# A change to a kernel

A Trainium2 kernel in raw Bass. Each change is traced through the code before it is run; then its result is given, and at the end why.

## The inputs

From the reference program:

~~~python
D_MODEL = 1024
BATCH = 1
SEQ = 512
DEPTH = 1
EPS = 1e-6
SSM_EXPAND = 2
D_INNER = SSM_EXPAND * D_MODEL
SSM_HEAD_DIM = 64
N_SSM_HEADS = D_INNER // SSM_HEAD_DIM
N_SSM_GROUPS = 4
D_STATE = 128
SSM_CONV = 4
SSM_CHUNK = 128
CONV_DIM = D_INNER + 2 * N_SSM_GROUPS * D_STATE
D_SC = D_MODEL
SC_CONV = 3
N_ATT_HEADS = 16
ATT_HEAD_DIM = 64
ATT_V_DIM = 64
Q_LORA = 384
KV_LORA = 256
N_IDX_HEADS = 8
D_IDX = 64
TOPK_MAX = 256
Q_BLOCK = 128
ATT_SCALE = ATT_HEAD_DIM ** -0.5
IDX_SCALE = (N_IDX_HEADS * D_IDX) ** -0.5
N_EXPERT_GROUPS = 4
EXPERTS_PER_GROUP = 4
N_EXPERTS = N_EXPERT_GROUPS * EXPERTS_PER_GROUP
D_EXPERT = 512
TOP_K_EXPERTS = 2
SPLIT_SIZES = (D_INNER, CONV_DIM, N_SSM_HEADS,
               D_SC, D_SC, D_SC,
               Q_LORA, KV_LORA, D_IDX, N_IDX_HEADS,
               D_MODEL, D_MODEL, D_MODEL)
SPLIT_POINTS = tuple(int(v) for v in np.cumsum(SPLIT_SIZES)[:-1])
N_IN = int(sum(SPLIT_SIZES))
F32 = jnp.float32
~~~

The reference program's inputs, by name, type and shape:

~~~text
x: float32 [1, 512, 1024]
norm1_g: float32 [1, 1024]
w_in: float32 [1, 1024, 12008]
ssm_conv_w: float32 [1, 4, 3072]
ssm_conv_b: float32 [1, 3072]
ssm_dt_bias: float32 [1, 32]
ssm_a_log: float32 [1, 32]
ssm_d: float32 [1, 32]
ssm_norm_g: float32 [1, 2048]
ssm_w_out: float32 [1, 2048, 1024]
sc_conv_w: float32 [1, 3, 1024]
sc_w_out: float32 [1, 1024, 1024]
att_q_norm_g: float32 [1, 384]
att_kv_norm_g: float32 [1, 256]
idx_k_norm_g: float32 [1, 64]
att_w_uq: float32 [1, 384, 16, 64]
idx_w_q: float32 [1, 384, 8, 64]
att_w_uk: float32 [1, 16, 64, 256]
att_w_uv: float32 [1, 16, 256, 64]
att_w_out: float32 [1, 1024, 1024]
mix_w_out: float32 [1, 1024, 1024]
norm2_g: float32 [1, 1024]
moe_w_group: float32 [1, 1024, 4]
moe_b_group: float32 [1, 4]
moe_w_expert: float32 [1, 1024, 16]
moe_b_expert: float32 [1, 16]
moe_w_gate: float32 [1, 16, 1024, 512]
moe_w_up: float32 [1, 16, 1024, 512]
moe_w_down: float32 [1, 16, 512, 1024]
final_norm_g: float32 [1024]
~~~

## The kernel

This version passes the check below. Parts that the changes do not touch are left out, as marked.

~~~python
from contextlib import ExitStack
import numpy as np
# ... lines 3 to 8 stand in the diff
P = 128
D = 1024
S = 512
KT = D // P
TT = S // P
EPS = 1e-6
D_INNER = 2048
# ... lines 16 to 22 left out
QT = Q_LORA // P
KV_LORA = 256
RT = KV_LORA // P
D_IDX = 64
# ... lines 27 to 33 left out
UNSEEN = -1e38
TAKEN = -3e38
EXPERTS = 16
# ... lines 37 to 42 stand in the diff
C_SC = C_KG + 1
C_CONV = C_SC + KT * SC_TAPS
C_NG = C_CONV + GROUPS * 6 * (TAPS + 1)
C_G2 = C_NG + D_INNER // P
NCOL = C_G2 + KT
# ... lines 48 to 52 left out
NROW = R_RB + EG + EXPERTS
class Marks:
    def __init__(self, eng, sem):
        self.eng, self.sem, self.n, self.base = eng, sem, 0, 0
    def mark(self, ins):
        ins.then_inc(self.sem, 1)
        self.n += 1
    def settle(self):
        self.eng.wait_ge(self.sem, self.base + self.n)
    def loop(self, i, per):
        self.before, self.per = self.n, per
        self.base, self.n = i * per + self.n, 0
    def end(self, reps):
        assert self.n == self.per, (self.n, self.per)
        self.base, self.n = 0, self.before + reps * self.per
def build(nc, t, debug=None):
    with ExitStack() as ctx:
        def sb(name, shape):
            return ctx.enter_context(nc.sbuf_tensor(name, shape, F32))
        sems = {}
        def sem(name):
            if name not in sems:
                sems[name] = ctx.enter_context(nc.semaphore(name))
            return sems[name]
        hT = sb("hT", [P, KT, S])
        gatedT = sb("gatedT", [P, KT, S])
        oT = sb("oT", [P, KT, S])
        WA = sb("WA", [P, 4096])
        WB = sb("WB", [P, 4096])
        WC = sb("WC", [P, 4096])
        WD = sb("WD", [P, 4096])
        arena = sb("arena", [P, 21504])
        cols = sb("cols", [P, NCOL])
        rows = sb("rows", [P, NROW])
        ident = sb("ident", [P, P])
        tri_le = sb("tri_le", [P, P])
        tri_gt = sb("tri_gt", [P, P])
        ones = sb("ones", [P, P])
        small = sb("small", [P, 256])
        dt_sb = sb("dt_sb", [P, TT, SSM_HEADS])
# ... lines 93 to 98 stand in the diff
            if len(shape) == 2:
                ap = ap.rearrange("p (a b) -> p a b", a=shape[0])
            if len(shape) == 3:
                ap = ap.rearrange("p (a b c) -> p a b c", a=shape[0], b=shape[1])
            return ap, at + n
        cqT, at = part(0, QT, S)
        kvn, at = part(at, TT, KV_LORA)
        kvnT, at = part(at, RT, S)
        kidxT, at = part(at, S)
        bias, at_att = part(at, P * (1 + 2 + 3 + 4))
        BIAS_AT = [0, P, 3 * P, 6 * P]
        x_sb, at = part(at_att, TT, D)
        kvraw, at = part(at, TT, KVC)
        qraw, at = part(at, TT, Q_LORA)
        kdup, at = part(at, TT, 2 * D_IDX)
        qiT, at = part(at, 4, S)
        relu, at = part(at, 2, S)
        sc_u, at = part(at, S + SC_TAPS - 1)
        sc_v, at = part(at, S)
        sc_w, at = part(at, S)
        assert at <= 21504
        qlatT, at = part(at_att, HQ * RT, S)
        probs, at = part(at, 4, S)
        PT, at = part(at, 2, TT, HQ * P)
# ... lines 123 to 128 left out
        ynT, at_local = part(0, D_INNER // P, S)
        xsT, at = part(at_local, 6, S)
        conv, at = part(at, 2, S)
        xdt, at = part(at, TT, S)
        xend, at = part(at, 2, S)
        y, at = part(at, TT, S)
        decay, at = part(at, 2, 4, P)
        da_tri, at = part(at, 2, 4, P)
        mix_m, at = part(at, 4, 4, P)
# ... lines 138 to 146 left out
        mergedT, at = part(at_local, KT, S)
        sig, at = part(at, 3, S)
        branch, at = part(at, 2, S)
        x2, at_moe = part(at, TT, D)
        w_merge = WA[:].rearrange("p (k n) -> p k n", k=32)
        w_gates = WB[:, 0:3072].rearrange("p (k j n) -> p k j n", k=KT, j=3)
# ... lines 153 to 170 stand in the diff
        wa_kv = WA[:, 0:KT * KVC].rearrange("p (k n) -> p k n", k=KT)
        wb_q = WB[:, 0:KT * Q_LORA].rearrange("p (k n) -> p k n", k=KT)
        wc_dt = WC[:, 0:KT * SSM_HEADS].rearrange("p (k n) -> p k n", k=KT)
        wd_idx = WD[:, 0:QT * 512].rearrange("p (k n) -> p k n", k=QT)
        w_sc = [w[:, 0:KT * 3 * P].rearrange("p (k j n) -> p k j n", k=KT, j=3) for w in (WA, WB)]
        ms = small[:, 0:4]
        rstd = small[:, 4:8]
        ms2 = small[:, 8:20]
        rstd2 = small[:, 20:32]
        m8 = small[:, 32:40]
        widx = small[:, 40:72].rearrange("p (t h) -> p t h", t=TT)
        powm = small[:, 72:84]
# ... lines 183 to 186 left out
        m16 = small[:, 100:104]
        r16 = small[:, 104:108]
# ... lines 189 to 191 left out
        def _(sp):
            sp.dma_start(x_sb, t["x"].rearrange("t p d -> p t d")).then_inc(sem("x_loaded"), 16)
            sp.dma_start(cols[:], t["cols"]).then_inc(sem("params_loaded"), 16)
            sp.dma_start(rows[:], t["rows"].broadcast_to([P, NROW])).then_inc(sem("params_loaded"), 16)
# ... lines 196 to 217 left out
            def load_group(g, first=False):
                if not first:
                    sp.wait_ge(sem("conv_in"), g * 6 - 2)
                sp.dma_start(WA[:], t["w_ssm_x"][g]).then_inc(sem("w_ssm_x_loaded"), 16)
                if not first:
                    sp.wait_ge(sem("conv_in"), g * 6)
                sp.dma_start(WB[:, 0:2048], t["w_ssm_bc"][g]).then_inc(sem("w_ssm_bc_loaded"), 16)
# ... lines 225 to 228 left out
                sp.dma_start(WC[:], t["w_z"][g]).then_inc(sem("w_z_loaded"), 16)
# ... lines 230 to 234 left out
            sp.dma_start(WA[:], t["w_merge"][0]).then_inc(sem("w_merge_loaded"), 16)
            sp.dma_start(WB[:, 0:3072], t["w_gates"][0]).then_inc(sem("w_gates_loaded"), 16)
            sp.wait_ge(sem("pair_done"), 12 * GROUPS - 8)
# ... lines 238 to 264 stand in the diff
            sp.wait_ge(sem("out_stored"), 16 * TT)
            if debug:
                debug(sp, sem, dict(oT=oT, ynT=ynT, x2=x2, hT=hT, cqT=cqT, kvn=kvn, kvnT=kvnT, kidxT=kidxT, bias=bias, gatedT=gatedT, dt_sb=dt_sb, ex_sb=ex_sb))
        @block.gpsimd
        def _(pool):
            def tri(ap, op, base, mult, step):
# ... lines 271 to 276 stand in the diff
            tri(ident[:], ALU.is_equal, 0, 1, -1)
            tri(tri_le[:], ALU.is_ge, 0, -1, 1)
            tri(tri_gt[:], ALU.is_gt, 0, 1, -1)
            pool.memset(bias[:, 0:P], 0.0).then_inc(sem("bias_zero"), 1)
            pool.wait_ge(sem("bias_zero"), 1)
            pool.affine_select(out=bias[:, 0:P], in_=bias[:, 0:P], compare_op=ALU.is_ge, fill=-BIG, base=0,
# ... lines 283 to 290 stand in the diff
                pool.affine_select(out=dg, in_=dg, compare_op=ALU.is_ge, fill=UNSEEN, base=0,
                                   pattern=[[-1, P]], channel_multiplier=1).then_inc(sem("score_hidden"), 1)
            own = Marks(pool, sem("pool_sc"))
            for u in range(2):
                pool.sem_inc(sem(f"sc_gated{u}"), 1)
            with pool.Fori(0, KT // 2) as i:
                own.loop(i, 2 * 7)
                for u in range(2):
# ... lines 299 to 314 left out
                    pool.tensor_copy(gatedT[:, 2 * i + u, :], sc_w).then_inc(sem(f"sc_gated{u}"), 1)
                own.end(KT // 2)
            with pool.Fori(0, GROUPS) as g:
# ... lines 318 to 324 left out
                for c in range(TT):
                    if c < TT - 1:
# ... lines 327 to 329 left out
                        ex = ex_sb[:, 1, c, bass.ds(g * GH, GH)].unsqueeze(2).to_broadcast([P, GH, HEAD])
                        pool.tensor_tensor(heads(xend[:, c % 2]), heads(xdt[:, c]), ex, ALU.mult).then_inc(sem("xend_ready"), 1)
                        triangle(2 * c + 2)
# ... lines 333 to 342 stand in the diff
            for k in range(KT):
                if k == 0:
# ... lines 345 to 348 left out
            for n, (w, cn, ready) in enumerate((
                    (wa_kv, KVC, "w_kv_loaded"), (wb_q, Q_LORA, "w_q_loaded"), (wc_dt, SSM_HEADS, "w_dt_loaded"))):
                pe.wait_ge(sem(ready), 16)
# ... lines 352 to 363 left out
            for j in range(QT + RT + 1):
# ... lines 365 to 367 left out
                for c in range(TT):
                    src = (qraw[:, c, j * P:(j + 1) * P] if j < QT else
# ... lines 370 to 386 left out
            for b in range(1, TT):
                for h in range(IDX_HEADS):
                    if n >= 2:
                        pe.wait_ge(sem("dots_taken"), n - 1)
                    half = slice(64 * (h % 2), 64 * (h % 2) + 64)
# ... lines 392 to 405 left out
            with pe.Fori(0, TT) as hg:
# ... lines 407 to 409 left out
                def half(h):
# ... lines 411 to 470 left out
                        pe.wait_ge(sem("y_taken"), g * 4 + j + 1)
# ... lines 472 to 531 left out
            pe.wait_ge(sem("y_taken"), 4 * GROUPS + 4)
            for u in range(2):
                pe.wait_ge(sem(f"sc_gated{u}"), KT // 2 + 1)
            with pe.Fori(0, KT) as n:
# ... lines 536 to 542 left out
                for j in range(3):
# ... lines 544 to 546 left out
                    ins.then_inc(sem("gate_done"), 1)
            pe.wait_ge(sem("w_mix_loaded"), 32)
            pe.wait_ge(sem("merged"), KT + 1)
            for b in range(8):
                c, half = b // 2, b % 2
# ... lines 552 to 554 left out
            pe.wait_ge(sem("h2_ready"), TT)
# ... lines 556 to 560 left out
            pe.wait_ge(sem("w_router_loaded"), 16)
            for c in range(TT):
                for k in range(KT):
# ... lines 564 to 588 stand in the diff
            for k in range(KT):
                act.wait_ge(sem("x_turned"), k + 1)
                act.activation(hT[:, k, :], psum[k][:], ACT.Copy, scale=cols[:, C_G1 + k:C_G1 + k + 1]).then_inc(sem("hT_ready"), 1)
            for c in range(TT):
                act.wait_ge(sem("kq_projected"), c + 1)
                act.activation(kvraw[:, c, :], psum[c][:, 0:KVC], ACT.Copy).then_inc(sem("kv_taken"), 1)
            for c in range(TT):
                act.wait_ge(sem("kq_projected"), TT + c + 1)
                act.activation(qraw[:, c, :], psum[4 + c][:, 0:Q_LORA], ACT.Copy).then_inc(sem("q_taken"), 1)
            act.wait_ge(sem("dtabs_ready"), 1)
            act.activation(da_sb[:], da_sb[:], ACT.Exp, scale=-1.0).then_inc(sem("dtexp_ready"), 1)
            act.activation(rows[:, R_ALOG:R_ALOG + SSM_HEADS], rows[:, R_ALOG:R_ALOG + SSM_HEADS], ACT.Exp).then_inc(sem("dtexp_ready"), 1)
            for j in range(QT + RT + 1):
                act.wait_ge(sem("latents_turned"), j + 1)
                src = psum[4 + j % 4][:]
# ... lines 604 to 668 left out
            act.sem_inc(sem("y_taken"), 4)
# ... lines 670 to 673 left out
            with act.Fori(0, GROUPS) as g:
                for j in range(6):
                    act.wait_ge(sem("conv_out"), g * 6 + j + 1)
                    act.activation(xsT[:, j, :], conv[:, j % 2], ACT.Silu,
                                   bias=cols[:, bass.ds(C_CONV + TAPS + g * 30 + j * 5, 1)]).then_inc(sem("conv_ready"), 1)
                for c in range(TT):
                    act.wait_ge(sem("pair_done"), g * 12 + c + 1)
                    act.activation(sz[:, c, :], psum[6 + c % 2][:], ACT.Silu).then_inc(sem("pair_taken"), 1)
                act.wait_ge(sem("b_turned"), g + 1)
                act.activation(b_tok, psum[4][:], ACT.Copy).then_inc(sem("btok_ready"), 1)
# ... lines 684 to 687 left out
                for j in range(4):
                    act.wait_ge(sem("y_turned"), g * 4 + j + 1)
                    act.activation(ynT[:, bass.ds(g * 4 + j, 1), :].rearrange("p o s -> p (o s)"), psum[j][:], ACT.Copy,
                                   scale=cols[:, bass.ds(C_NG + g * 4 + j, 1)]).then_inc(sem("y_taken"), 1)
            act.sem_inc(sem("gate_taken"), 3)
            with act.Fori(0, KT) as n:
                for j in range(3):
                    act.wait_ge(sem("gate_done"), n * 3 + j + 1)
                    act.wait_ge(sem("branch_taken"), n * 3 + j + 1)
                    act.activation(sig[:, j, :], psum[3 + j][:], ACT.Sigmoid).then_inc(sem("gate_taken"), 1)
            for k in range(KT):
                act.wait_ge(sem("h2_turned"), k + 1)
                act.activation(h2T[:, k, :], psum[k][:], ACT.Copy, scale=cols[:, C_G2 + k:C_G2 + k + 1]).then_inc(sem("h2T_ready"), 1)
            act.wait_ge(sem("rt_in"), 1)
# ... lines 702 to 715 stand in the diff
                own.settle()
            dve.tensor_scalar(ms, ms, 1.0 / D, EPS, ALU.mult, ALU.add).then_inc(sem("ms_ready"), 1)
            dve.wait_ge(sem("rstd_ready"), 1)
            for c in range(TT):
                dve.tensor_scalar(x_sb[:, c, :], x_sb[:, c, :], rstd[:, c:c + 1], None, ALU.mult).then_inc(sem("xn_ready"), 1)
# ... lines 721 to 729 left out
            for c in range(TT):
                own.mark(dve.tensor_tensor_reduce(sq[:, 0:Q_LORA], qraw[:, c, :], qraw[:, c, :], 1.0, 0.0, ALU.mult, ALU.add, ms2[:, c:c + 1]))
# ... lines 732 to 738 stand in the diff
                dve.wait_ge(sem("kq_projected"), 2 * TT + c + 1)
                own.mark(dve.tensor_tensor(dt_sb[:, c, :], psum[c][:, 0:SSM_HEADS], dtb, ALU.add))
            own.settle()
# ... lines 742 to 748 stand in the diff
                                                  in1=rows[:, R_KVG:R_KVG + KV_LORA], op0=ALU.mult, op1=ALU.mult))
                for u in range(2):
                    own.mark(dve.tensor_scalar(kdup[:, c, u * D_IDX:(u + 1) * D_IDX], kvraw[:, c, KV_LORA:KV_LORA + D_IDX],
                                               rstd2[:, 8 + c:9 + c], None, ALU.mult))
            own.settle()
            dve.tensor_scalar(widx, kvraw[:, :, KV_LORA + D_IDX:KVC], IDX_SCALE, None, ALU.mult).then_inc(sem("latents_scaled"), 3)
# ... lines 755 to 807 left out
            with dve.Fori(0, TT) as hg:
                def largest(s):
# ... lines 810 to 813 left out
                    dve.tensor_tensor_reduce(probs[:, s % 4, 0:n], psum[2 + s % 2][:, 0:n], bias[:, BIAS_AT[b]:BIAS_AT[b] + n],
                                             1.0, TAKEN, ALU.add, ALU.max, pmax[:, s % 4:s % 4 + 1]).then_inc(sem("logits_taken"), 1)
                    dve.wait_ge(sem("logits_taken"), hg * 16 + s + 1 + 2)
                    dve.tensor_scalar(nmax[:, s % 4:s % 4 + 1], pmax[:, s % 4:s % 4 + 1], -ATT_SCALE, None, ALU.mult).then_inc(sem("max_ready"), 1)
                def divide(s):
                    n = (s // HQ + 1) * P
                    dve.wait_ge(sem("exp_done"), hg * 16 + s + 1)
                    dve.reciprocal(pinv[:, s % 4:s % 4 + 1], psums[:, s % 4:s % 4 + 1]).then_inc(sem("pinv_ready"), 1)
                    dve.wait_ge(sem("pinv_ready"), hg * 16 + s + 1)
                    pr = probs[:, s % 4, 0:n]
                    dve.tensor_scalar(pr, pr, pinv[:, s % 4:s % 4 + 1], None, ALU.mult).then_inc(sem("probs_ready"), 1)
                def take_olat(b):
                    for r in range(RT):
                        dve.wait_ge(sem("olat_done"), hg * 8 + 2 * b + r + 1)
# ... lines 828 to 835 left out
                take_olat(TT - 1)
            dve.wait_ge(sem("head_done"), 14 * TT)
# ... lines 838 to 844 stand in the diff
                    w = [cols[:, bass.ds(C_CONV + k + g * 30 + j * 5, 1)] for k in range(TAPS)]
                    a, src = conv[:, j % 2], psum[j][:]
# ... lines 847 to 867 left out
                for c in range(TT):
# ... lines 869 to 872 left out
                    if c < TT - 1:
# ... lines 874 to 876 left out
                        else:
# ... lines 878 to 881 left out
                            dve.tensor_tensor(state, state, psum[5][:], ALU.add).then_inc(sem("state_ready"), 1)
# ... lines 883 to 896 left out
                dve.tensor_scalar(m16, m16, 1.0 / 512, EPS, ALU.mult, ALU.add).then_inc(sem("yms_ready"), 1)
                dve.wait_ge(sem("yrstd_ready"), g + 1)
                for c in range(TT):
                    dve.tensor_scalar(y[:, c], y[:, c], r16[:, c:c + 1], None, ALU.mult).then_inc(sem("yn_ready"), 1)
                own.end(GROUPS)
# ... lines 902 to 908 stand in the diff
                for j in range(3):
                    dve.wait_ge(sem("branch_done"), n * 3 + j + 1)
# ... lines 911 to 913 left out
                    if j == 1:
                        own.mark(dve.tensor_tensor(branch[:, 0], branch[:, 0], branch[:, 1], ALU.add))
                        own.settle()
                    if j == 2:
# ... lines 918 to 925 stand in the diff
                a = x2[:, c, half * 512:(half + 1) * 512]
                own.mark(dve.tensor_tensor(a, a, psum[b][:], ALU.add))
            own.settle()
            def mean_squares(name):
                for c in range(TT):
# ... lines 931 to 938 stand in the diff
                own.mark(ins)
                own.settle()
            def b4(ap, inner):
                return ap.unsqueeze(len(ap.shape)).to_broadcast(list(ap.shape) + [inner])
# ... lines 943 to 948 left out
            def r4(j):
                return rsc[:, j, 0:TT * 4].rearrange("p (c g) -> p c g", c=TT)
# ... lines 951 to 957 stand in the diff
            dve.wait_ge(sem("logits_out"), 1)
            do(dve.tensor_copy(glog, logits[:, :, 0:EG]))
            do(dve.tensor_reduce(gmax, glog, AX_X, ALU.max))
            dve.tensor_tensor(gx, glog, b4(gmax, 4), ALU.subtract).then_inc(sem("rt_in"), 1)
# ... lines 962 to 970 left out
            dve.tensor_tensor(rsc[:, 10, 0:TT], l2, l1, ALU.subtract).then_inc(sem("rt_in"), 1)
            dve.wait_ge(sem("rt_exp"), 2)
            do(dve.tensor_reduce(pg, r4(2), AX_X, ALU.add))
            do(dve.tensor_scalar(g1, rsc[:, 10, 0:TT], 1.0, None, ALU.add))
# ... lines 975 to 1001 stand in the diff
                                         op0=ALU.mult, op1=ALU.mult).then_inc(sem("out_ready"), 1)
def heads(ap):
# ... lines 1004 to 1013 left out
    at = np.cumsum([0] + sizes)
# ... lines 1015 to 1065 left out
~~~

## The check

Each version is built for the chip and then run in the instruction-level simulator with its race detector on. The run must end, and the outputs must be finite and agree with the reference within bounds. A version can fail by a data race, a semaphore race, a deadlock, NaN or inf, wrong values, a read of memory that it has not written, or a refusal by the build. The simulator fills memory that was never written with NaN and refuses most reads of bytes that still belong to an earlier tile.

## Change 1, to the kernel above

~~~diff
--- before.py
+++ after.py
@@ -3,6 +3,8 @@
 import concourse.bass as bass
 from concourse import mybir
 F32 = mybir.dt.float32
+U32 = mybir.dt.uint32
+I32 = mybir.dt.int32
 ALU = mybir.AluOpType
 ACT = mybir.ActivationFunctionType
 AX_X = mybir.AxisListType.X
@@ -37,6 +39,8 @@
 EG = 4
 F_EXP = 512
 FT = F_EXP // P
+EXTRA = 7
+TILES = EXPERTS + EXTRA
 C_G1 = 0
 C_QG = C_G1 + KT
 C_KG = C_QG + QT
@@ -93,6 +97,13 @@
         da_sb = sb("da_sb", [P, TT, SSM_HEADS])
         ex_sb = sb("ex_sb", [P, 3, TT, SSM_HEADS])
         psum = [ctx.enter_context(nc.psum_tensor(f"bank{b}", [P, 512], F32)) for b in range(8)]
+        h2_dram = nc.dram_tensor("h2_dram", (S, D), F32, kind="Internal").ap()
+        y_dram = nc.dram_tensor("y_dram", (TILES * P, D), F32, kind="Internal").ap()
+        token_of = ctx.enter_context(nc.sbuf_tensor("token_of", [P, 24], U32))
+        slot_of = ctx.enter_context(nc.sbuf_tensor("slot_of", [P, 2, TT], U32))
+        extra_of = ctx.enter_context(nc.sbuf_tensor("extra_of", [P, 8], I32))
+        place_now = ctx.enter_context(nc.sbuf_tensor("place_now", [P, 1], U32))
+        iota_i = ctx.enter_context(nc.sbuf_tensor("iota_i", [P, P + TT], I32))
         def part(at, *shape):
             n = int(np.prod(shape))
             ap = arena[:, at:at + n]
@@ -153,18 +164,33 @@
         w_mix = [w[:].rearrange("p (k n) -> p k n", k=KT) for w in (WC, WD)]
         h2, at = part(0, TT, D)
         h2T = hT
-        hidT, at = part(at, FT, S)
-        sg, at = part(at, 2, S)
-        assert at <= at_local
+        f_flat, o_flat = (b[:].rearrange("p k s -> p (k s)") for b in (gatedT, oT))
+        w_exp = [[w.rearrange("p (k n) -> p k n", k=k) for w, k in zip(ws, (KT, KT, FT))]
+                 for ws in ((WA[:], WB[:], WC[:]), (f_flat, o_flat, arena[:, 4096:8192]))]
+        gath, at = part(at_local, 2, D)
+        hgT, at = part(at, 2, KT, P)
+        sg, at = part(at, F_EXP)
+        hid, at = part(at, F_EXP)
+        hidT, at = part(at, FT, P)
+        yt, at = part(at, D)
+        assert at <= at_moe - TT * D
+        pick = arena[:, at_local:at_local + 4 * D].rearrange("p (u m d) -> p u m d", u=2, m=2)
         w_router = WD[:, 0:KT * (EG + EXPERTS)].rearrange("p (k n) -> p k n", k=KT)
         final_g = WD[:, 1024:1024 + D]
-        w_gate = WA[:].rearrange("p (k n) -> p k n", k=KT)
-        w_up = WB[:].rearrange("p (k n) -> p k n", k=KT)
-        w_down = WC[:].rearrange("p (k n) -> p k n", k=FT)
         NR = EG + EXPERTS
         rt = at_moe
         logits, rt = part(rt, TT, NR)
-        rsc, rt = part(rt, 24, TT * EXPERTS)
+        rsc, rt = part(rt, 22, TT * EXPERTS)
+        first, second, chosen, place, ahead, beyond, big = (rsc[:, j, :].rearrange("p (c e) -> p c e", c=TT) for j in (1, 2, 19, 20, 21, 8, 9))
+        count, extras, upto = (rsc[:, 18, 16 * j:16 * j + 16] for j in range(3))
+        tile_at, place_at = (rsc[:, 4, 8 * j:8 * j + 8].rearrange("p (m c) -> p m c", m=2) for j in range(2))
+        extra_at = rsc[:, 4, 16:24]
+        iota_row, rt = part(rt, P)
+        one_extra, rt = part(rt, EXTRA, EXPERTS)
+        token_id, rt = part(rt, TT)
+        at_one = 2048
+        one_hot = WD[:, at_one:at_one + 8 * P].rearrange("p (a j) -> p a j", a=8)
+        tile_hot = WD[:, at_one + 8 * P:at_one + 8 * P + 8 * 24].rearrange("p (a j) -> p a j", a=8)
         assert rt <= 21504
         sc_in = oT[:].rearrange("p k s -> p (k s)")[:, 0:6 * S].rearrange("p (a b c) -> p a b c", a=2, b=3)
         sq = WD[:, 3072:4096]
@@ -238,27 +264,57 @@
             sp.dma_start(WC[:], t["w_mix"][0]).then_inc(sem("w_mix_loaded"), 16)
             sp.wait_ge(sem("y_taken"), 4 * GROUPS + 4)
             sp.dma_start(WD[:], t["w_mix"][1]).then_inc(sem("w_mix_loaded"), 16)
-            sp.dma_start(x2, t["x"].rearrange("t p d -> p t d")).then_inc(sem("x2_loaded"), 16)
+            sp.dma_start(x2, t["x"].rearrange("t p d -> p t d")).then_inc(sem("x_loaded"), 16)
             with sp.Fori(1, KT) as n:
                 sp.wait_ge(sem("branch_done"), n * 3)
                 sp.dma_start(WA[:], t["w_merge"][n]).then_inc(sem("w_merge_loaded"), 16)
                 sp.wait_ge(sem("gate_done"), n * 3)
                 sp.dma_start(WB[:, 0:3072], t["w_gates"][n]).then_inc(sem("w_gates_loaded"), 16)
+            def flat(ap):
+                return ap.rearrange("p k n -> p (k n)")
             sp.wait_ge(sem("branch_done"), KT * 3)
-            sp.dma_start(WA[:], t["w_gate"][0]).then_inc(sem("w_gate_loaded"), 16)
+            sp.dma_start(WA[:], t["w_gate"][0]).then_inc(sem("w_gate0_loaded"), 16)
+            sp.dma_start(flat(w_exp[1][0]), t["w_gate"][1]).then_inc(sem("w_gate1_loaded"), 16)
             sp.wait_ge(sem("gate_done"), KT * 3)
-            sp.dma_start(WB[:], t["w_up"][0]).then_inc(sem("w_up_loaded"), 16)
+            sp.dma_start(WB[:], t["w_up"][0]).then_inc(sem("w_up0_loaded"), 16)
+            sp.dma_start(flat(w_exp[1][1]), t["w_up"][1]).then_inc(sem("w_up1_loaded"), 16)
+            sp.dma_start(flat(w_exp[1][2]), t["w_down"][1]).then_inc(sem("w_down1_loaded"), 16)
             sp.wait_ge(sem("mix_done"), 8)
-            sp.dma_start(WC[:], t["w_down"][0]).then_inc(sem("w_down_loaded"), 16)
+            sp.dma_start(WC[:], t["w_down"][0]).then_inc(sem("w_down0_loaded"), 16)
             sp.dma_start(WD[:, 0:KT * (EG + EXPERTS)], t["w_router"]).then_inc(sem("w_router_loaded"), 16)
-            sp.dma_start(WD[:, 1024:1024 + D], t["final_g"].broadcast_to([P, D])).then_inc(sem("final_g_loaded"), 16)
-            with sp.Fori(1, EXPERTS) as e:
-                sp.wait_ge(sem("gate_up_done"), e * 8 - 1)
-                sp.dma_start(WA[:], t["w_gate"][e]).then_inc(sem("w_gate_loaded"), 16)
-                sp.wait_ge(sem("gate_up_done"), e * 8)
-                sp.dma_start(WB[:], t["w_up"][e]).then_inc(sem("w_up_loaded"), 16)
-                sp.wait_ge(sem("down_done"), e * 8)
-                sp.dma_start(WC[:], t["w_down"][e]).then_inc(sem("w_down_loaded"), 16)
+            sp.dma_start(final_g, t["final_g"].broadcast_to([P, D])).then_inc(sem("final_g_loaded"), 16)
+            sp.wait_ge(sem("h2_ready"), TT)
+            sp.dma_start(h2_dram.rearrange("(c p) d -> p c d", p=P), h2).then_inc(sem("h2_stored"), 16)
+            sp.sem_inc(sem("e_y_stored"), 16)
+            sp.sem_inc(sem("x_y_stored"), 16)
+            def reload(T, u):
+                sp.wait_ge(sem("e_gate_done"), T + 1)
+                sp.dma_start(flat(w_exp[u][0]), t["w_gate"][T + 2]).then_inc(sem(f"w_gate{u}_loaded"), 16)
+                sp.wait_ge(sem("e_up_done"), T + 1)
+                sp.dma_start(flat(w_exp[u][1]), t["w_up"][T + 2]).then_inc(sem(f"w_up{u}_loaded"), 16)
+                sp.wait_ge(sem("e_down_done"), 2 * T + 2)
+                sp.dma_start(flat(w_exp[u][2]), t["w_down"][T + 2]).then_inc(sem(f"w_down{u}_loaded"), 16)
+            def store_rows(T, slot, pre):
+                sp.wait_ge(sem(pre + "y_taken"), 2 * T + 2 + 2)
+                sp.dma_start(y_dram[bass.ds(slot * P, P), :], yt).then_inc(sem(pre + "y_stored"), 16)
+            with sp.Fori(0, EXPERTS // 2 - 1) as i:
+                for u in range(2):
+                    reload(2 * i + u, u)
+                    store_rows(2 * i + u, 2 * i + u, "e_")
+            for T in (EXPERTS - 2, EXPERTS - 1):
+                store_rows(T, T, "e_")
+            sp.wait_ge(sem("planned"), 1)
+            n_extra = sp.value_load(extra_of[0:1, 7:8], min_val=0, max_val=EXTRA)
+            with sp.Fori(0, EXTRA) as x:
+                with sp.If(x < n_extra):
+                    e = sp.value_load(extra_of[0:1, bass.ds(x, 1)], min_val=0, max_val=EXPERTS - 1)
+                    sp.wait_ge(sem("x_y_stored"), x * 16 + 16)
+                    for w, b in zip(("w_gate", "w_up", "w_down"), w_exp[0]):
+                        sp.dma_start(flat(b), t[w][bass.ds(e, 1)].rearrange("o p n -> p (o n)")).then_inc(sem("x_w_loaded"), 16)
+                    store_rows(x, x + EXPERTS, "x_")
+                    sp.wait_ge(sem("x_y_stored"), x * 16 + 32)
+            sp.wait_ge(sem("e_y_stored"), EXPERTS * 16 + 16)
+            sp.sem_inc(sem("rows_stored"), 1)
             for c in range(TT):
                 sp.wait_ge(sem("out_ready"), c + 1)
                 sp.dma_start(t["out"][c], x2[:, c, :]).then_inc(sem("out_stored"), 16)
@@ -271,6 +327,8 @@
                 pool.affine_select(out=ap, in_=ones[:], compare_op=op, fill=0.0, base=base,
                                    pattern=[[step, P]], channel_multiplier=mult).then_inc(sem("consts_ready"), 1)
             pool.memset(ones[:], 1.0).then_inc(sem("ones_ready"), 1)
+            pool.iota(iota_i[:, 0:P], pattern=[[1, P]], base=0, channel_multiplier=0).then_inc(sem("iota_ready"), 1)
+            pool.iota(iota_i[:, P:], pattern=[[P, TT]], base=0, channel_multiplier=1).then_inc(sem("iota_ready"), 1)
             pool.memset(powm, -0.5).then_inc(sem("ones_ready"), 1)
             pool.memset(sc_u, 0.0).then_inc(sem("ones_ready"), 1)
             pool.wait_ge(sem("ones_ready"), 3)
@@ -283,8 +341,8 @@
                                pattern=[[-1, P]], channel_multiplier=1).then_inc(sem("consts_ready"), 1)
             pool.wait_ge(sem("ms_ready"), 1)
             pool.tensor_tensor(rstd, ms, powm[:, 0:4], ALU.pow).then_inc(sem("rstd_ready"), 1)
-            pool.wait_ge(sem("ms2_ready"), 1)
-            pool.tensor_tensor(rstd2, ms2, powm[:, 0:12], ALU.pow).then_inc(sem("rstd2_ready"), 1)
+            pool.wait_ge(sem("ms_ready"), 2)
+            pool.tensor_tensor(rstd2, ms2, powm[:, 0:12], ALU.pow).then_inc(sem("rstd_ready"), 1)
             for b in range(1, TT):
                 pool.wait_ge(sem("score_ready"), b)
                 dg = bias[:, BIAS_AT[b] + b * P:BIAS_AT[b] + (b + 1) * P]
@@ -333,10 +391,39 @@
                         triangle(2 * c + 3)
                 pool.wait_ge(sem("yms_ready"), g + 1)
                 pool.tensor_tensor(r16, m16, powm[:, 0:4], ALU.pow).then_inc(sem("yrstd_ready"), 1)
-            pool.wait_ge(sem("ms3_ready"), 1)
-            pool.tensor_tensor(rstd, ms, powm[:, 0:4], ALU.pow).then_inc(sem("rstd3_ready"), 1)
-            pool.wait_ge(sem("ms4_ready"), 1)
-            pool.tensor_tensor(rstd, ms, powm[:, 0:4], ALU.pow).then_inc(sem("rstd4_ready"), 1)
+            pool.wait_ge(sem("ms_ready"), 3)
+            pool.tensor_tensor(rstd, ms, powm[:, 0:4], ALU.pow).then_inc(sem("rstd_ready"), 1)
+            pool.wait_ge(sem("planned"), 1)
+            pool.wait_ge(sem("h2_stored"), 16)
+            for T in range(EXPERTS + 1):
+                if T >= 2:
+                    pool.wait_ge(sem("e_hg_turned"), T - 1)
+                pool.indirect_dma_start(out=gath[:, T % 2, :], out_offset=None, in_=h2_dram,
+                                        in_offset=bass.IndirectOffsetOnAxis(ap=token_of[:, T:T + 1], axis=0)
+                                        ).then_inc(sem(f"e_hg{T % 2}_loaded"), 16)
+            pool.wait_ge(sem("e_hg_turned"), EXPERTS + 1)
+            pool.sem_inc(sem("place_ready"), 1)
+            n_extra = pool.value_load(extra_of[0:1, 7:8], min_val=0, max_val=EXTRA)
+            with pool.Fori(0, EXTRA) as x:
+                with pool.If(x < n_extra):
+                    pool.wait_ge(sem("x_hg_turned"), x + 1)
+                    pool.tensor_tensor(r16, r16, r16, ALU.add)
+                    pool.tensor_copy(place_now[:], token_of[:, bass.ds(x + EXPERTS, 1)]).then_inc(sem("place_ready"), 1)
+                    pool.wait_ge(sem("place_ready"), x + 2)
+                    pool.tensor_tensor(m16, m16, m16, ALU.add)
+                    pool.indirect_dma_start(out=gath[:, 0, :], out_offset=None, in_=h2_dram,
+                                            in_offset=bass.IndirectOffsetOnAxis(ap=place_now[:, 0:1], axis=0)
+                                            ).then_inc(sem("x_hg0_loaded"), 16)
+            pool.wait_ge(sem("rows_stored"), 1)
+            for c in range(TT):
+                if c >= 2:
+                    pool.wait_ge(sem("rows_added"), 2 * c - 2)
+                for m in range(2):
+                    pool.indirect_dma_start(out=pick[:, c % 2, m, :], out_offset=None, in_=y_dram,
+                                            in_offset=bass.IndirectOffsetOnAxis(ap=slot_of[:, m, c:c + 1], axis=0)
+                                            ).then_inc(sem(f"rows{c % 2}_loaded"), 16)
+            pool.wait_ge(sem("ms_ready"), 4)
+            pool.tensor_tensor(rstd, ms, powm[:, 0:4], ALU.pow).then_inc(sem("rstd_ready"), 1)
         @block.tensor
         def _(pe):
             pe.wait_ge(sem("consts_ready"), 3)
@@ -564,25 +651,58 @@
                     ins = pe.matmul(psum[7][:, c * NR:(c + 1) * NR], h2T[:, k, c * P:(c + 1) * P], w_router[:, k, :],
                                     start=k == 0, stop=k == KT - 1)
             ins.then_inc(sem("routed"), 1)
-            pe.wait_ge(sem("logits_out"), 1)
-            with pe.Fori(0, EXPERTS) as e:
+            pe.wait_ge(sem("chosen"), 1)
+            for c in range(TT):
+                for d in range(c + 1):
+                    pe.matmul(psum[4][:, c * EXPERTS:(c + 1) * EXPERTS], (tri_le if d == c else ones)[:], chosen[:, d, :],
+                              start=d == 0, stop=d == c)
+            for c in range(TT):
+                ins = pe.matmul(psum[4][:, TT * EXPERTS:(TT + 1) * EXPERTS], ones[:], chosen[:, c, :], start=c == 0, stop=c == TT - 1)
+            ins.then_inc(sem("counted"), 1)
+            pe.wait_ge(sem("one_hot_ready"), 8)
+            for a in range(8):
+                ins = pe.matmul(psum[5][:, 0:24], one_hot[:, a, :], tile_hot[:, a, :], start=a == 0, stop=a == 7)
+            ins.then_inc(sem("placed"), 1)
+            def turn_tokens(T, u, loaded, pre):
+                pe.wait_ge(sem(f"{pre}hg{u}_loaded"), loaded)
+                pe.wait_ge(sem(pre + "hgT_ready"), T + 1)
+                for k in range(KT):
+                    ins = pe.transpose(psum[2 + k // 4][:, k % 4 * P:(k % 4 + 1) * P], gath[:, u, k * P:(k + 1) * P], ident[:])
+                ins.then_inc(sem(pre + "hg_turned"), 1)
+            def expert_tile(T, u, pre, loads, between):
+                pe.wait_ge(sem(pre + "hgT_ready"), T + 2)
+                for j, name in enumerate(("gate", "up")):
+                    pe.wait_ge(sem(loads[j][0]), loads[j][1])
+                    pe.wait_ge(sem(pre + ("sg_ready", "hid_ready")[j]), T + 1)
+                    for k in range(KT):
+                        ins = pe.matmul(psum[j][:], hgT[:, u, k, :], w_exp[u][j][:, k, :], start=k == 0, stop=k == KT - 1)
+                    ins.then_inc(sem(f"{pre}{name}_done"), 1)
+                between()
+                pe.wait_ge(sem(pre + "hid_ready"), T + 2)
+                pe.wait_ge(sem(pre + "hidT_ready"), T + 1)
                 for f in range(FT):
-                    for j, (w, ready) in enumerate(((w_gate, "w_gate_loaded"), (w_up, "w_up_loaded"))):
-                        if f == 0:
-                            pe.wait_ge(sem(ready), e * 16 + 16)
-                        pe.wait_ge(sem("hid_ready"), e * 4 + f + 1)
-                        for k in range(KT):
-                            ins = pe.matmul(psum[2 * j + f % 2][:], w[:, k, f * P:(f + 1) * P], h2T[:, k, :], start=k == 0, stop=k == KT - 1)
-                        ins.then_inc(sem("gate_up_done"), 1)
-                pe.wait_ge(sem("w_down_loaded"), e * 16 + 16)
-                pe.wait_ge(sem("hid_ready"), e * 4 + 4 + 2)
-                for b in range(8):
-                    c, half = b // 2, b % 2
-                    pe.wait_ge(sem("down_taken"), e * 8 + b + 1)
+                    ins = pe.transpose(psum[4][:, f * P:(f + 1) * P], hid[:, f * P:(f + 1) * P], ident[:])
+                ins.then_inc(sem(pre + "hid_turned"), 1)
+                pe.wait_ge(sem(pre + "hidT_ready"), T + 2)
+                pe.wait_ge(sem(loads[2][0]), loads[2][1])
+                for half in range(2):
+                    pe.wait_ge(sem(pre + "y_taken"), 2 * T + half + 1)
                     for f in range(FT):
-                        ins = pe.matmul(psum[4 + b % 4][:], hidT[:, f, c * P:(c + 1) * P], w_down[:, f, half * 512:(half + 1) * 512],
+                        ins = pe.matmul(psum[5 + half][:], hidT[:, f, :], w_exp[u][2][:, f, half * 512:(half + 1) * 512],
                                         start=f == 0, stop=f == FT - 1)
-                    ins.then_inc(sem("down_done"), 1)
+                    ins.then_inc(sem(pre + "down_done"), 1)
+            pe.wait_ge(sem("planned"), 1)
+            turn_tokens(0, 0, 16, "e_")
+            with pe.Fori(0, EXPERTS // 2) as i:
+                for u in range(2):
+                    T = 2 * i + u
+                    expert_tile(T, u, "e_", [(f"w_{w}{u}_loaded", i * 16 + 16) for w in ("gate", "up", "down")],
+                                lambda: turn_tokens(T + 1, 1 - u, i * 16 + 16 + 16 * u, "e_"))
+            n_extra = pe.value_load(extra_of[0:1, 7:8], min_val=0, max_val=EXTRA)
+            with pe.Fori(0, EXTRA) as x:
+                with pe.If(x < n_extra):
+                    turn_tokens(x, 0, x * 16 + 16, "x_")
+                    expert_tile(x, 0, "x_", [("x_w_loaded", x * 48 + 48)] * 3, lambda: None)
         @block.scalar
         def _(act):
             act.wait_ge(sem("params_loaded"), 32)
@@ -702,14 +822,32 @@
             act.activation(rsc[:, 2, 0:16], rsc[:, 1, 0:16], ACT.Exp).then_inc(sem("rt_exp"), 1)
             act.wait_ge(sem("rt_in"), 2)
             act.activation(rsc[:, 10, 0:4], rsc[:, 10, 0:4], ACT.Exp).then_inc(sem("rt_exp"), 1)
-            with act.Fori(0, EXPERTS) as e:
-                for f in range(FT):
-                    act.wait_ge(sem("gate_up_done"), e * 8 + 2 * f + 1)
-                    act.wait_ge(sem("hid_ready"), e * 4 + f + 1)
-                    act.activation(sg[:, f % 2, :], psum[f % 2][:], ACT.Silu).then_inc(sem("sg_ready"), 1)
+            def expert_tile(T, pre):
+                act.wait_ge(sem(pre + "gate_done"), T + 1)
+                act.wait_ge(sem(pre + "hid_ready"), T + 1)
+                act.activation(sg, psum[0][:], ACT.Silu).then_inc(sem(pre + "sg_ready"), 1)
+                act.wait_ge(sem(pre + "hid_turned"), T + 1)
+                act.activation(hidT.rearrange("p f j -> p (f j)"), psum[4][:], ACT.Copy).then_inc(sem(pre + "hidT_ready"), 1)
+                for half in range(2):
+                    act.wait_ge(sem(pre + "down_done"), 2 * T + half + 1)
+                    if half == 0:
+                        act.wait_ge(sem(pre + "y_stored"), T * 16 + 16)
+                    act.activation(yt[:, half * 512:(half + 1) * 512], psum[5 + half][:], ACT.Copy).then_inc(sem(pre + "y_taken"), 1)
+            act.wait_ge(sem("planned"), 1)
+            for pre in ("e_", "x_"):
+                act.sem_inc(sem(pre + "sg_ready"), 1)
+                act.sem_inc(sem(pre + "hidT_ready"), 1)
+                act.sem_inc(sem(pre + "y_taken"), 2)
+            with act.Fori(0, EXPERTS) as T:
+                expert_tile(T, "e_")
+            act.wait_ge(sem("e_y_stored"), EXPERTS * 16 + 16)
+            n_extra = act.value_load(extra_of[0:1, 7:8], min_val=0, max_val=EXTRA)
+            with act.Fori(0, EXTRA) as x:
+                with act.If(x < n_extra):
+                    expert_tile(x, "x_")
         @block.vector
         def _(dve):
-            own = Marks(dve, sem("dve_pre"))
+            own = Marks(dve, sem("dve_own"))
             dve.wait_ge(sem("x_loaded"), 16)
             for c in range(TT):
                 own.mark(dve.tensor_tensor_reduce(sq, x_sb[:, c, :], x_sb[:, c, :], 1.0, 0.0, ALU.mult, ALU.add, ms[:, c:c + 1]))
@@ -732,7 +870,7 @@
                 own.settle()
             own.mark(dve.tensor_scalar(ms2[:, 0:4], ms2[:, 0:4], 1.0 / Q_LORA, EPS, ALU.mult, ALU.add))
             own.mark(dve.tensor_scalar(ms2[:, 4:8], ms2[:, 4:8], 1.0 / KV_LORA, EPS, ALU.mult, ALU.add))
-            dve.tensor_scalar(ms2[:, 8:12], ms2[:, 8:12], 1.0 / D_IDX, EPS, ALU.mult, ALU.add).then_inc(sem("ms2_ready"), 1)
+            dve.tensor_scalar(ms2[:, 8:12], ms2[:, 8:12], 1.0 / D_IDX, EPS, ALU.mult, ALU.add).then_inc(sem("ms_ready"), 1)
             own.settle()
             dtb = rows[:, R_DTB:R_DTB + SSM_HEADS]
             for c in range(TT):
@@ -742,7 +880,7 @@
             own.mark(dve.tensor_scalar(da_sb[:], dt_sb[:], -1.0, None, ALU.mult))
             own.settle()
             dve.tensor_tensor(da_sb[:], da_sb[:], dt_sb[:], ALU.max).then_inc(sem("dtabs_ready"), 1)
-            dve.wait_ge(sem("rstd2_ready"), 1)
+            dve.wait_ge(sem("rstd_ready"), 2)
             for c in range(TT):
                 own.mark(dve.tensor_scalar(qraw[:, c, :], qraw[:, c, :], rstd2[:, c:c + 1], None, ALU.mult))
                 own.mark(dve.scalar_tensor_tensor(out=kvn[:, c, :], in0=kvraw[:, c, 0:KV_LORA], scalar=rstd2[:, 4 + c:5 + c],
@@ -838,7 +976,6 @@
             dve.sem_inc(sem("cb_ready"), 1)
             dve.sem_inc(sem("m_ready"), 2)
             dve.sem_inc(sem("off_taken"), 1)
-            own = Marks(dve, sem("dve_ssd"))
             with dve.Fori(0, GROUPS) as g:
                 own.loop(i=g, per=6 * 3 + 3 * TT + 3 + 2)
                 for j in range(6):
@@ -902,7 +1039,6 @@
             dve.wait_ge(sem("y_taken"), 4 * GROUPS + 4)
             dve.sem_inc(sem("branch_taken"), 3)
             dve.sem_inc(sem("merged"), 1)
-            own = Marks(dve, sem("dve_merge"))
             with dve.Fori(0, KT) as n:
                 own.loop(n, 1)
                 dve.wait_ge(sem("merged"), n + 1)
@@ -918,8 +1054,7 @@
                         dve.tensor_tensor(mergedT[:, bass.ds(n, 1), :].rearrange("p o s -> p (o s)"), branch[:, 0], branch[:, 1],
                                           ALU.add).then_inc(sem("merged"), 1)
                 own.end(KT)
-            own = Marks(dve, sem("dve_post"))
-            dve.wait_ge(sem("x2_loaded"), 16)
+            dve.wait_ge(sem("x_loaded"), 32)
             for b in range(8):
                 c, half = b // 2, b % 2
                 dve.wait_ge(sem("mix_done"), b + 1)
@@ -931,8 +1066,8 @@
                     own.mark(dve.tensor_tensor_reduce(h2[:, c, :], x2[:, c, :], x2[:, c, :], 1.0, 0.0, ALU.mult, ALU.add, ms[:, c:c + 1]))
                 own.settle()
                 dve.tensor_scalar(ms, ms, 1.0 / D, EPS, ALU.mult, ALU.add).then_inc(sem(name), 1)
-            mean_squares("ms3_ready")
-            dve.wait_ge(sem("rstd3_ready"), 1)
+            mean_squares("ms_ready")
+            dve.wait_ge(sem("rstd_ready"), 3)
             for c in range(TT):
                 dve.tensor_scalar(h2[:, c, :], x2[:, c, :], rstd[:, c:c + 1], None, ALU.mult).then_inc(sem("h2_ready"), 1)
             def do(ins):
@@ -951,7 +1086,6 @@
             r1, gmax, l1, l2, pg, g1, g2 = (rsc[:, 11 + j, 0:TT] for j in range(7))
             glog, ohg, t4, ing, oh1, oh2, gx, t4b = (r4(j) for j in (0, 3, 4, 5, 6, 7, 1, 8))
             big16 = rsc[:, 18, :].rearrange("p (c j g) -> p c j g", c=TT, j=4)
-            comb = rsc[:, 19, :].rearrange("p (c e) -> p c e", c=TT)
             dve.wait_ge(sem("routed"), 1)
             dve.tensor_tensor(logits, psum[7][:, 0:TT * NR].rearrange("p (c n) -> p c n", c=TT),
                               rows[:, R_RB:R_RB + NR].unsqueeze(1).to_broadcast([P, TT, NR]), ALU.add).then_inc(sem("logits_out"), 1)
@@ -975,27 +1109,89 @@
             do(dve.tensor_tensor(g1, g1, pg, ALU.mult))
             do(dve.reciprocal(g1, g1))
             do(dve.tensor_tensor(g2, g1, rsc[:, 10, 0:TT], ALU.mult))
-            do(dve.tensor_tensor(oh1, oh1, b4(g1, 4), ALU.mult))
-            do(dve.tensor_tensor(oh2, oh2, b4(g2, 4), ALU.mult))
-            do(dve.tensor_tensor(oh1, oh1, oh2, ALU.add))
-            for j in range(4):
-                do(dve.tensor_tensor(comb[:, :, 4 * j:4 * j + 4], oh1, b4(ohg[:, :, j], 4), ALU.mult))
-            dve.sem_inc(sem("hid_ready"), 2)
-            dve.sem_inc(sem("down_taken"), 4)
-            with dve.Fori(0, EXPERTS) as e:
-                for f in range(FT):
-                    dve.wait_ge(sem("gate_up_done"), e * 8 + 2 * f + 2)
-                    dve.wait_ge(sem("sg_ready"), e * 4 + f + 1)
-                    dve.tensor_tensor(hidT[:, f, :], sg[:, f % 2, :], psum[2 + f % 2][:], ALU.mult).then_inc(sem("hid_ready"), 1)
-                for b in range(8):
-                    c, half = b // 2, b % 2
-                    a = x2[:, c, half * 512:(half + 1) * 512]
-                    dve.wait_ge(sem("down_done"), e * 8 + b + 1)
-                    dve.scalar_tensor_tensor(out=a, in0=psum[4 + b % 4][:], scalar=comb[:, c, bass.ds(e, 1)], in1=a,
-                                             op0=ALU.mult, op1=ALU.add).then_inc(sem("down_taken"), 1)
-            dve.wait_ge(sem("down_taken"), 8 * EXPERTS + 4)
-            mean_squares("ms4_ready")
-            dve.wait_ge(sem("rstd4_ready"), 1)
+            for m, oh in ((first, oh1), (second, oh2)):
+                for j in range(4):
+                    own.mark(dve.tensor_tensor(m[:, :, 4 * j:4 * j + 4], oh, b4(ohg[:, :, j], 4), ALU.mult))
+            own.settle()
+            dve.tensor_tensor(chosen, first, second, ALU.add).then_inc(sem("chosen"), 1)
+            dve.wait_ge(sem("iota_ready"), 2)
+            own.mark(dve.tensor_copy(iota_row, iota_i[:, 0:P]))
+            own.mark(dve.tensor_copy(token_id, iota_i[:, P:]))
+            own.settle()
+            dve.wait_ge(sem("counted"), 1)
+            own.mark(dve.tensor_scalar(place, psum[4][:, 0:TT * EXPERTS].rearrange("p (c e) -> p c e", c=TT), -1.0, None, ALU.add))
+            do(dve.tensor_copy(count, psum[4][:, TT * EXPERTS:(TT + 1) * EXPERTS]))
+            own.mark(dve.tensor_scalar(ahead, place, float(P), None, ALU.is_ge))
+            do(dve.tensor_scalar(extras, count, float(P), None, ALU.is_gt))
+            own.mark(dve.tensor_scalar(beyond, ahead, 1.0, None, ALU.mult))
+            for j in (2, 3):
+                own.mark(dve.scalar_tensor_tensor(out=ahead, in0=place, scalar=float(j * P), in1=ahead, op0=ALU.is_ge, op1=ALU.add))
+                do(dve.scalar_tensor_tensor(out=extras, in0=count, scalar=float(j * P), in1=extras, op0=ALU.is_gt, op1=ALU.add))
+            do(dve.tensor_tensor_scan(upto, ones[:, 0:EXPERTS], extras, 0.0, ALU.mult, ALU.add))
+            own.mark(dve.scalar_tensor_tensor(out=extras, in0=upto, scalar=EXPERTS - 1.0, in1=extras, op0=ALU.add, op1=ALU.subtract))
+            own.mark(dve.scalar_tensor_tensor(out=place, in0=ahead, scalar=-float(P), in1=place, op0=ALU.mult, op1=ALU.add))
+            own.settle()
+            do(dve.tensor_tensor(extras, extras, iota_row[:, 0:EXPERTS], ALU.subtract))
+            def over_tokens(ap):
+                return ap.unsqueeze(1).to_broadcast([P, TT, EXPERTS])
+            do(dve.tensor_tensor(beyond, beyond, over_tokens(extras), ALU.mult))
+            do(dve.tensor_tensor(ahead, ahead, beyond, ALU.add))
+            do(dve.tensor_tensor(ahead, ahead, over_tokens(iota_row[:, 0:EXPERTS]), ALU.add))
+            for j, m in enumerate((first, second)):
+                for src, out in ((ahead, tile_at), (place, place_at)):
+                    do(dve.tensor_tensor(big, m, src, ALU.mult))
+                    do(dve.tensor_reduce(out[:, j, :], big, AX_X, ALU.add))
+            for j in range(2):
+                for c in range(TT):
+                    own.mark(dve.tensor_scalar(tile_hot[:, 4 * j + c, :], iota_row[:, 0:24], tile_at[:, j, c:c + 1], token_id[:, c:c + 1],
+                                               ALU.is_equal, ALU.mult))
+                    own.settle()
+                    dve.tensor_scalar(one_hot[:, 4 * j + c, :], iota_row, place_at[:, j, c:c + 1], None,
+                                      ALU.is_equal).then_inc(sem("one_hot_ready"), 1)
+            own.mark(dve.scalar_tensor_tensor(out=slot_of[:], in0=tile_at, scalar=float(P), in1=place_at, op0=ALU.mult, op1=ALU.add))
+            xe = one_extra
+            do(dve.tensor_tensor(xe, upto.unsqueeze(1).to_broadcast([P, EXTRA, EXPERTS]),
+                                 iota_row[:, 0:EXTRA].unsqueeze(2).to_broadcast([P, EXTRA, EXPERTS]), ALU.is_le))
+            do(dve.tensor_reduce(extra_at[:, 0:EXTRA], xe, AX_X, ALU.add))
+            own.mark(dve.tensor_copy(extra_of[:, 0:EXTRA], extra_at[:, 0:EXTRA]))
+            own.mark(dve.tensor_copy(extra_of[:, 7:8], upto[:, EXPERTS - 1:EXPERTS]))
+            own.settle()
+            dve.wait_ge(sem("placed"), 1)
+            dve.tensor_copy(token_of[:], psum[5][:, 0:24]).then_inc(sem("planned"), 1)
+            for pre in ("e_", "x_"):
+                dve.sem_inc(sem(pre + "hgT_ready"), 1)
+                dve.sem_inc(sem(pre + "hid_ready"), 1)
+            dve.sem_inc(sem("x_hg_turned"), 1)
+            def take_tokens(T, u, pre, credit=0):
+                dve.wait_ge(sem(pre + "hg_turned"), T + 1 + credit)
+                for b in range(2):
+                    gain = cols[:, C_G2 + 4 * b:C_G2 + 4 * b + 4].unsqueeze(2).to_broadcast([P, 4, P])
+                    ins = dve.tensor_tensor(hgT[:, u, 4 * b:4 * b + 4, :], psum[2 + b][:].rearrange("p (k j) -> p k j", k=4), gain, ALU.mult)
+                ins.then_inc(sem(pre + "hgT_ready"), 1)
+            def hidden(T, pre):
+                dve.wait_ge(sem(pre + "up_done"), T + 1)
+                dve.wait_ge(sem(pre + "sg_ready"), T + 2)
+                dve.tensor_tensor(hid, sg, psum[1][:], ALU.mult).then_inc(sem(pre + "hid_ready"), 1)
+            take_tokens(0, 0, "e_")
+            with dve.Fori(0, EXPERTS // 2) as i:
+                for u in range(2):
+                    hidden(2 * i + u, "e_")
+                    take_tokens(2 * i + u + 1, 1 - u, "e_")
+            n_extra = dve.value_load(extra_of[0:1, 7:8], min_val=0, max_val=EXTRA)
+            with dve.Fori(0, EXTRA) as x:
+                with dve.If(x < n_extra):
+                    take_tokens(x, 0, "x_", credit=1)
+                    hidden(x, "x_")
+            for c in range(TT):
+                dve.wait_ge(sem(f"rows{c % 2}_loaded"), 32 * (c // 2) + 32)
+                for m, share in ((0, g1), (1, g2)):
+                    if c + m:
+                        dve.wait_ge(sem("rows_added"), 2 * c + m)
+                    dve.scalar_tensor_tensor(out=x2[:, c, :], in0=pick[:, c % 2, m, :], scalar=share[:, c:c + 1], in1=x2[:, c, :],
+                                             op0=ALU.mult, op1=ALU.add).then_inc(sem("rows_added"), 1)
+            dve.wait_ge(sem("rows_added"), 2 * TT)
+            mean_squares("ms_ready")
+            dve.wait_ge(sem("rstd_ready"), 4)
             dve.wait_ge(sem("final_g_loaded"), 16)
             for c in range(TT):
                 dve.scalar_tensor_tensor(out=x2[:, c, :], in0=x2[:, c, :], scalar=rstd[:, c:c + 1], in1=final_g,
~~~

### Trace

1. Hunks in order.
 - Dtypes, `EXTRA = 7`, `TILES = 23`.
 - Two DRAM scratch tensors and five small SBUF tensors.
 - Arena regions `gath, hgT, sg, hid, hidT, yt, pick`, with `w_exp` in two sets; `rsc` is cut to 22 and one-hots go into WD.
 - SP: loads, reloads, row stores, extra tiles, `rows_stored`.
 - Pool: iotas, merged `ms_ready`/`rstd_ready`, gathers.
 - PE: counting and placing matmuls, then per-expert tiles on banks 0 to 6.
 - ACT: Silu, hidT and y copies.
 - DVE: one `Marks` on `dve_own`, routing plan, `take_tokens`, `hidden`, final sums.

2. Does one `Marks` survive several loops? `loop` sets `base = i * per + self.n`, and `end` sets `n = before + reps * per`. A loop entered at n = 40 with per = 1 and 8 trips settles at 40 + i + 1 and leaves 48. The counts carry on.

3. Merged semaphores. `ms_ready` is raised at the ms, ms2, third and fourth means, and Pool waits for 1, 2, 3, 4. `rstd_ready` mirrors it, and DVE waits for 1 to 4. `x_loaded` reaches 16, and the second load is waited for at 32. The second load is issued after `y_taken`, long after the first was consumed. No partial count can stand in.

4. Space. `at_local` = 16·512 = 8192. `gath` 8192–10240, `hgT` 10240–12288, `sg` to 12800, `hid` to 13312, `hidT` to 13824, `yt` to 14848. `at_moe - TT*D` = 18944 − 4096 = 14848, so the assert holds with equality. From 18944: logits 80, rsc 1408, iota_row 128, one_extra 112, token_id 4, giving 20676, below 21504. `one_hot` and `tile_hot` end at WD column 3264; `sq` there is dead. New SBUF tensors are 96 + 32 + 32 + 4 + 528 = 692 bytes per partition. Arena, WA–WD and the three big tiles take 200704 bytes; NROW's parts are left out, so the total cannot be formed exactly.

5. Routing plan. `first` sits in rsc 1, `second` in 2, `beyond` in 8, `big` in 9; the sources oh1, oh2, ohg are rows 6, 7, 3, and g1, g2 are 16, 17. Nothing live is overwritten. For an expert with 130 tokens, place 129 gives ahead 1, and the tile is e + (upto − extras + 15 − e) + 1 = 16 + earlier extras, with place 1. At most 7 extras arise from 1024 choices over 16 experts. `slot_of` and `extra_of` are settled before the copy that raises `planned`, so the value loads read written bytes.

6. Counting in PSUM. Groups in bank 4 start and finish one after another. The Trainium skill's PSUM page says `first_mm` clears only bits, over the bank, so finished groups keep their data. The next group's columns start fresh. DVE reads both counts before `planned`, and PE waits for `planned` before reusing banks 4 and 5.

7. Expert loop, T = 0. `turn_tokens(0)` needs `e_hgT_ready` 1 (credit) and the load at 16. `take_tokens(0)` raises it to 2, and `expert_tile(0)` waits for T + 2 = 2. Gate waits for `sg_ready` 1, up for `hid_ready` 1. `turn_tokens(1)` waits for `e_hgT_ready` 2. hid waits for 2. Down halves wait for `e_y_taken` 1 and 2, both credits. ACT's y copy needs `e_y_stored` 16, the credit; SP stores at `y_taken` 4. T = 7: gate waits for w_gate1 at 3·16 + 16 = 64, the fourth load. SP's order `reload(T)` then `store_rows(T)` needs only store T−1, already issued. No cycle.

8. Last trip, T = 15. PE calls `turn_tokens(16)`, which waits for `e_hgT_ready` 17 and writes banks 2 and 3, then raises `e_hg_turned` to 17. DVE does `hidden(15)`, then `take_tokens(16, 0)`, reading banks 2 and 3 and writing `hgT[:, 0]`, raising `e_hgT_ready` to 18. Who waits for 18? `expert_tile(T)` waits for T + 2, at most 17 for T = 15; `turn_tokens(16)` waits for 17. No line waits for 18. PE goes on with `hid_ready` 17, which `hidden(15)` raises, before `take_tokens(16)` on DVE. So nothing after it in tile 15 inherits that completion.

9. Follow this with at least one extra tile. Pool waits for `e_hg_turned` 17 (PE) and `x_hg_turned` 1 (a credit given before the expert loop), then gathers. PE's `turn_tokens(0, 0, 16, "x_")` waits for `x_hg0_loaded` 16 and `x_hgT_ready` 1, again the early credit. It then writes banks 2 and 3. DVE's read of those banks in `take_tokens(16)` is unordered with that write. The PSUM page warns that a TensorE write and a VectorE read on one bank and quadrant collide.

10. Follow it with no extra tiles. SP waits for `e_y_stored` 272, whose chain is store, ACT, PE, `hidden(15)`; then `rows_stored`. Pool gathers c = 1 with no `rows_added` wait into `pick[:, 1, 0]`, arena 10240–11264. `hgT[:, 0]` is 10240–11264, the same bytes. DVE's write there in `take_tokens(16)` is not on the chain. Could ACT or PE pick up a later DVE mark? ACT waits for `hid_ready` 16 at T = 15, PE for 17. Neither follows `take_tokens(16)`. So the two writes have no order.

11. Remaining places. `place_now` is rewritten only after `x_hg_turned` x + 1, so the former gather has landed. The adds on `r16` and `m16` touch dead values. Weights for x = 0 go into `w_exp[0]` after `e_y_taken` 34 was met for tile 15, so PE has finished with them. `x_hg_turned` takes a DVE credit and PE increments, but PE's first needs the gather that waited for the credit, so order holds. `rows{c%2}_loaded` is waited for at its full 32 and 64.

12. Weighing. Plan, counts and values look right, and no deadlock appears. The unconsumed lookahead tile 16 leaves a DVE access unordered on both branches: banks 2 and 3 with extras, `hgT[:, 0]` under `pick` without. In time DVE finishes long before, so only a detector that follows semaphore order would report it. The forecast is a data race.

Verdict before the run: it fails with a data race (chance of passing: 36 in 100).

### Result

The version failed with a data race.

~~~text
RaceCondition: Single-core race (core 0)
WRITE(arena) without proper synchronization with prior op WRITE(arena) which is DVE instruction #1123, but this WRITE is only synchronized with DVE instructions through #1122. The current op is SDMA packets on SWDGE queue 0 (qPoolDynamic) engines 0,1,2,3,4,5,6,7,8,9,10,11,12,13,14,15 (#19 on engine 0).
Prior Instruction I-4249 : DVE TensorTensor wait:S[e_hg_turned]>=R[DVE_tmp_4244] out=[dt.float32@arena_set+10240:[[21504, 128], [1, 512]]] in=[dt.float32@bank2_set:[[512, 128], [1, 512]], dt.float32@cols_set+172:[[180, 128], [1, 4], [0, 128]]] op=AluOpType.mult 
Current Instruction I-741 :  PL DMACopy out=[dt.float32@arena_set+10240:[[21504, 128], [1, 1024]]] in=[dt.float32@y_dram_set:[[1024, 2944], [1, 1024]], dt.uint32@slot_of_set+1:[[8, 128], [1, 1]], R[Pool_last_index_739]] queue=qPoolDynamic mode=Copy oob_is_err=True cce_op=AluOpType.bypass single_packet=False ant_dge_precooked=False  update:S[rows1_loaded]+=16
~~~

## Trying a fix

Steps 8 and 10 found this: the prior write at arena 10240 is `hgT[:, 0]` in `take_tokens(16)`, and the current one is the gather into `pick[:, 1, 0]`. Step 9 gives the same gap on banks 2 and 3. Pool must wait for `e_hgT_ready` 18 before either branch.

~~~diff
--- before.py
+++ after.py
@@ -403,4 +403,5 @@
                                         ).then_inc(sem(f"e_hg{T % 2}_loaded"), 16)
             pool.wait_ge(sem("e_hg_turned"), EXPERTS + 1)
+            pool.wait_ge(sem("e_hgT_ready"), EXPERTS + 2)
             pool.sem_inc(sem("place_ready"), 1)
             n_extra = pool.value_load(extra_of[0:1, 7:8], min_val=0, max_val=EXTRA)
~~~

The credit and 17 calls of `take_tokens` bring `e_hgT_ready` to exactly 18, so the wait ends. It precedes the `pick` gathers and the extra gathers, and PE's extra tiles inherit it through `x_hg0_loaded`. DVE's last call needs only PE's turn of tile 16, so no cycle arises. The rest of the tail, never reached in the failing run, is the remaining risk; its counts of `rows_added` and `ms_ready` agree. Chance of passing: 85 in 100.

The patched version passed the check.

The patched version passes, so the added Pool wait orders the reported pair and ends without deadlock; the patched version was not run on a chip. It cures the fault. It gives up the overlap of tile 16's multiplies with the first extra gather into `gath[:, 0]`. "Pool must wait" there is too strong: waits before the `pick` gathers and in PE before its extra tiles would also do. An extra tile would itself have ordered the reported pair, through `x_hgT_ready`, PE, ACT and SP's store, so the failing run took none. Nothing shown says that the patched run took one, so the order on banks 2 and 3 rests on reading alone.

## Why change 1 failed

Rule: two writes to the same bytes, one by an engine and one by a DMA that another engine issues, need a semaphore path between them. It comes from the message, and the Trainium skill's architecture overview calls unsynchronised access to the same memory a real hazard. Before the change the expert loop had no lookahead tile and no gathers, and its bank reuse waited for `hid_ready` or `down_taken`.

A late DVE write would overwrite part of the gathered rows; the store chain probably lets DVE finish first, but nothing shown times it. Whether a chip would be harmed is unsettled.

The trace in hindsight. The forecast was right, and step 10 decided it; step 8's 17 against 18 recounts correctly. Step 12's "DVE finishes long before" is a guess about time; no run shows it. Step 9's second fault, on banks 2 and 3, was never reported by a run. By reading, the patched version closes it as well, because PE's first extra tile waits for `x_hg0_loaded`, whose gather Pool now issues after the new wait. The first result settles that no hidden mark ordered the two arena writes.

To carry over. When a software-pipelined loop prepares one item beyond its last use, check whether anything waits for that final producer's count, or for a count ordered after it, before its buffer or bank is reused under another name.
